# A change to a kernel

A Trainium2 kernel in Tile. Each change is traced through the code before it is run; then its result is given, and at the end why.

## The inputs

From the reference program:

~~~python
D_MODEL = 1024
BATCH = 1
SEQ = 128
DEPTH = 2
DEC_BATCH = 1
DEC_SEQ = 512
PAST_LEN = 128
GRID_W = 64
D_MIX = D_MODEL
MIX_W = D_MIX // 4
CHUNK = 128
EPS = 1e-6
SSD_HEAD_DIM = 64
SSD_HEADS = MIX_W // SSD_HEAD_DIM
SSD_GROUPS = 2
SSD_STATE = 64
SSD_CONV = 4
SSD_XBC = MIX_W + 2 * SSD_GROUPS * SSD_STATE
SSD_COLS = MIX_W + SSD_XBC + 2 * SSD_HEADS
RET_HEADS = 4
RET_HEAD_DIM = MIX_W // RET_HEADS
ROPE_BASE = 10000.0
RET_COLS = 4 * MIX_W
S5_GROUP_CH = 16
S5_GROUPS = MIX_W // S5_GROUP_CH
S5_STATE = 64
S5_COLS = MIX_W
LRU_BLOCKS = 4
LRU_BLOCK = MIX_W // LRU_BLOCKS
LRU_CONV = 4
LRU_C = 8.0
LRU_COLS = 2 * MIX_W
IN_COLS = SSD_COLS + RET_COLS + S5_COLS + LRU_COLS
D_FF = ((8 * D_MODEL // 3 + 127) // 128) * 128
FFN_CONV = 3
kernel_name = 'hybrid_diffusion_parallel_ssm_step'
_first_inputs = setup_inputs
_narrow_inputs = setup_inputs
~~~

The reference program's inputs, by name, type and shape:

~~~text
x_prompt: float32 [1, 128, 1024]
x_sample: float32 [1, 512, 1024]
state_ssd: float32 [1, 2, 2, 4, 64, 64]
state_ret: float32 [1, 2, 2, 4, 64, 64]
state_s5: float32 [1, 2, 2, 16, 64, 2]
state_lru: float32 [1, 2, 2, 256]
c: float32 [1, 1024]
c_ctx: float32 [1024]
norm1_w: float32 [2, 1024]
norm2_w: float32 [2, 1024]
mod_w: float32 [2, 1024, 6144]
mod_b: float32 [2, 6144]
w_in: float32 [2, 1024, 2568]
ssd_conv_w: float32 [2, 4, 512]
ssd_conv_b: float32 [2, 512]
ssd_dt_bias: float32 [2, 2, 4]
ssd_a_log: float32 [2, 2, 4]
ssd_d: float32 [2, 4]
ssd_norm_w: float32 [2, 256]
ret_gn_w: float32 [2, 256]
s5_lam_re: float32 [2, 2, 16, 64]
s5_lam_im: float32 [2, 2, 16, 64]
s5_log_step: float32 [2, 2, 16]
s5_b_re: float32 [2, 16, 64, 16]
s5_b_im: float32 [2, 16, 64, 16]
s5_c_re: float32 [2, 16, 16, 64]
s5_c_im: float32 [2, 16, 16, 64]
s5_d: float32 [2, 256]
s5_glu_w: float32 [2, 256, 512]
lru_conv_w: float32 [2, 4, 256]
lru_conv_b: float32 [2, 256]
lru_wa: float32 [2, 2, 4, 64, 64]
lru_ba: float32 [2, 2, 4, 64]
lru_wx: float32 [2, 2, 4, 64, 64]
lru_bx: float32 [2, 2, 4, 64]
lru_lambda: float32 [2, 2, 256]
w_out: float32 [2, 1024, 1024]
ffn_w_up: float32 [2, 1024, 5632]
ffn_conv_w: float32 [2, 3, 2816]
ffn_conv_b: float32 [2, 2816]
ffn_w_down: float32 [2, 2816, 1024]
final_norm_w: float32 [1024]
~~~

## The kernel

This version passes the check below. Parts that the changes do not touch are left out, as marked.

~~~python
from contextlib import ExitStack
import numpy as np
import concourse.bass as bass
import concourse.tile as tile
from concourse import mybir
from concourse._compat import with_exitstack
F32 = mybir.dt.float32
F32R = mybir.dt.float32r
I32 = mybir.dt.int32
AF = mybir.ActivationFunctionType
ALU = mybir.AluOpType
PSUM = bass.MemoryType.PSUM
DRAM = bass.MemoryType.DRAM
P = 128
NT = 640
PGW = 648
PGB = 656
P0, S0 = 2, 133
EPS = 1e-6
L = 2
HALF = ((0, 320), (320, 320))
HO = (1, 0)
SEG = (((0, 128, P0), (128, 192, S0)), ((0, 320, S0 + 192),))
CSEG = (((0, 128, 1), (128, 192, 0)), ((0, 320, 0),))
GRP = (6, 6, 6, 4)
NF = 22
TB = 81
SK = 4
PB = "c"
EXTRA = ''
TBA = 0
PCP = 1
TSC = 1
TSZ = 1
TSR = 1
LB = 1
FPS = 2
ST = 'AAC'
MR = 'C'
ORDER = ("s5 gb lru lru gb ssd ssd z lru ssd z ret ret ssd ret ssd ret ret ret ret",
         "s5 ssd gb lru ssd lru gb z lru ssd z ret ssd ret ret ssd ret ret ret ret")
RAWS = 5
SPLITS = 5
_PAR = [
    ("norm1", 8), ("norm2", 8), ("mod_b", 48), ("scw", 16), ("scb", 4), ("dtb", 8), ("alog", 8),
    ("sd", 2), ("snw", 2), ("gnw", 2), ("lre", 16), ("lim", 16), ("lst", 16), ("s5i", 32),
    ("lcw", 8), ("lcb", 2), ("lba", 4), ("lbx", 4), ("lam", 4), ("lri", 4), ("fcw", 66), ("fcb", 22),
]
PAR = {}
# ... lines 50 to 53 left out
NPAR = _o
_CST = [
    ("idn", 128), ("ones", 128), ("triU", 128), ("triL", 128), ("cen", 128), ("j64", 128),
    ("rdec", 512), ("rrow", 512), ("rtail", 8), ("rcd", 4),
]
CST = {}
# ... lines 60 to 63 left out
NCST = _o
@with_exitstack
def hybrid_kernel(ctx: ExitStack, tc: tile.TileContext, I, O, dbg=None):
    nc = tc.nc
    fresh, last = {}, {}
    hold = [None, None]
    sec = ["start"]
    class Eng:
        def __init__(self, e):
            self.e = e
        def __getattr__(self, name):
            f = getattr(self.e, name)
            def call(*a, **k):
                r = f(*a, **k)
                if dbg is not None and hasattr(r, "ins"):
                    dbg[r.ins.name] = sec[0]
                out = a[0] if a else k.get("out", k.get("out_ap"))
# ... lines 81 to 83 left out
                if tag is not None:
                    if tag in last:
                        tc.add_manual_dep(ins, last[tag], order, reason="tiles in order")
                    last[tag] = ins.name
                if hold[0] is not None:
                    tc.add_manual_dep(ins, hold[0], order, reason="after")
# ... lines 90 to 92 left out
    V, G, A, T, SP = Eng(nc.vector), Eng(nc.gpsimd), Eng(nc.scalar), Eng(nc.tensor), Eng(nc.sync)
    def pool(name, bufs=1, **kw):
        return ctx.enter_context(tc.tile_pool(name=name, bufs=bufs, **kw))
    cst = pool("cst")
    pgp = pool("pg")
    wp = pool("wp", 3)
    smp = pool("sm")
    psp = pool("ps", 1, space=PSUM)
    drm = pool("drm", space=DRAM)
    PAGES = {"A": 12, "B": 12, "C": 12, "Ya": 2, "Yb": 2, "Yc": 2, "Yd": 2, "H": 16}
    if EXTRA:
        PAGES[EXTRA] += 1
    BANKS = {"mm": 3, "a": 1, "b": 2, "c": 1, "mod": 1}
    def page(tag, dt=F32, name="pg"):
        t = pgp.tile([P, PGB if tag == "B" else PGW], dt, tag=tag, name=name, bufs=PAGES[tag])
        fresh[t.tensor.name] = tag
        return t
    def paged(tag, shape, name, dt=F32):
        n = int(np.prod(shape))
        t = page(tag, dt, name)[:, :n]
        if len(shape) == 1:
            return t
        names = "abcd"[:len(shape)]
        return t.rearrange(f"p ({' '.join(names)}) -> p {' '.join(names)}", **dict(zip(names[1:], shape[1:])))
    def bank(tag):
        t = psp.tile([P, 512], F32, tag=tag, name=tag, bufs=BANKS[tag])
        fresh[t.tensor.name] = tag
        return t
    def r2f(ap):
        return ap.bitcast(F32)
    ct = cst.tile([P, NCST], F32, name="ct")
    ret0 = CST["rdec"][0]
    def load_consts(part):
        w = slice(0, ret0) if part == 0 else slice(ret0, NCST)
        SP.dma_start(ct[:, w], I["cst"][:, w])
    def C(name):
        o, w = CST[name]
        return ct[:, o:o + w]
    glob = cst.tile([P, 24], F32, name="glob")
    SP.dma_start(glob, I["glob"])
    par = [cst.tile([P, NPAR], F32, name=f"par{l}") for l in range(L)]
    SP.dma_start(par[0], I["par"][0])
    c_eps = cst.tile([P, 1], F32, name="c_eps")
    V.memset(c_eps, EPS)
    c_tiny = cst.tile([P, 1], F32, name="c_tiny")
    V.memset(c_tiny, 1e-30)
    idn = C("idn")
    def pr(l, name, i=0, n=None):
        o, w = PAR[name]
        return par[l][:, o + i:o + (w if n is None else i + n)]
    x = [None] * 8
    xd = [drm.tile([8, P, NT], F32, name=f"xd{l}") for l in range(L)]
    def load_x(l):
        for k in range(8):
            x[k] = page("B", name="x")[:, :NT]
            SP.dma_start(x[k], I["x"][k] if l == 0 else xd[l][k])
    lo_eng = [G, V]
    lo_i = [0]
    def wsplit(ap, n, cut=512, le=None, tag=None):
        out = []
        for c0 in range(0, n, cut):
            w = min(cut, n - c0)
            raw = wp.tile([P, 512], F32, tag="raw", name="raw", bufs=RAWS)
            SP.dma_start(raw[:, :w], ap[:, c0:c0 + w])
            if tag:
                hi, lo = page(tag, F32R, "whi")[:, :512], page(tag, F32R, "wlo")[:, :512]
            else:
                hi = wp.tile([P, 512], F32R, tag="hi", name="hi", bufs=SPLITS)
                lo = wp.tile([P, 512], F32R, tag="lo", name="lo", bufs=SPLITS)
            A.copy(hi[:, :w], raw[:, :w])
            lo_i[0] += 1
            (le or lo_eng[lo_i[0] % len(lo_eng)]).tensor_tensor(lo[:, :w], raw[:, :w], r2f(hi[:, :w]), op=ALU.subtract)
            out.append((c0, c0 + w, hi, lo))
        return out
    def split(src, hi, lo, eng=None):
        A.copy(hi, src)
        (eng or G).tensor_tensor(lo, src, r2f(hi), op=ALU.subtract)
    def mm3(ps, wh, wl, mh, ml, first, last):
        T.matmul(ps, wh, mh, start=first, stop=False)
        T.matmul(ps, wh, ml, start=False, stop=False)
        T.matmul(ps, wl, mh, start=False, stop=last)
    def col_tile(w, act, nk=8, width=128, halves=(0, 1), col=None, ks=None, out=None):
        col = col or (lambda k: k * width)
        some = ks or range(nk)
        old = sec[0]
        sec[0] = old + "*"
        out = [out] if out is not None else [bank("mm") for _ in halves]
        for c0, c1, hi, lo in w:
            ks = [k for k in some if c0 <= col(k) < c1]
            for ps, h in zip(out, halves):
                o, n = HALF[h]
                for k in ks:
                    c = slice(col(k) - c0, col(k) - c0 + width)
                    mm3(ps[:width, :n], hi[:, c], lo[:, c], act[k][0][:, o:o + n], act[k][1][:, o:o + n],
                        k == 0, k == nk - 1)
        sec[0] = old
        return out
    def first_tiles(units, act, steps=None):
        ws = [wsplit(u, 1024, le=G) for u in units]
        out = [[None, None] for _ in ws]
        for ks in steps or ():
            for h in HO:
                for i, (w, o) in enumerate(zip(ws, out)):
                    if o[h] is None:
                        o[h] = bank("a" if i and h == HO[1] else "mm")
                    col_tile(w, act, halves=(h,), ks=ks, out=o[h])
        if steps:
            return out
        for h in HO:
            for w, o in zip(ws, out):
                o[h], = col_tile(w, act, halves=(h,))
        return out
    s4 = cst.tile([P, 8, 32], F32, name="s4")
    G.memset(s4, 0.0)
    A.activation(s4[:, :, 0:2], glob[:, 8:24].rearrange("p (k c) -> p k c", c=2), AF.Silu)
    mod0 = cst.tile([P, 2, 8, 2], F32, name="mod0")
    modT = [[mod0[:, c] if l == 0 and c < 2 else cst.tile([P, 8, 2], F32, name=f"mod{l}_{c}") for c in range(6)]
            for l in range(L)]
    def mod_first(q):
        ps = bank("mod")
        for k in range(8):
            if k % 2 == 0:
                raws = [page(MR, name="mraw")[:, :512] for _ in range(2)]
                for c in range(2):
                    SP.dma_start(raws[c], I["mod0"][q, c, k // 2])
            for c in range(2):
                j = 2 * (k % 2) + c
                T.matmul(ps[32 * j:32 * j + 32, 0:256], s4[:, k, :], raws[c][:, 256 * (k % 2):256 * (k % 2) + 256],
                         start=k < 2, stop=k > 5, tile_position=(0, 32 * j))
        tt = smp.tile([P, 16, 32], F32, tag="modtt", name="modtt")[:, 0:8]
        V.transpose(tt, ps[:, 0:256].rearrange("p (b r) -> p b r", r=32))
        tl = smp.tile([64, 16, 2], F32, tag="modtl", name="modtl")[:, 0:8]
        V.tensor_copy(tl, tt[64:128, :, 0:2])
        V.tensor_tensor(tl, tl, tt[0:64, :, 0:2], op=ALU.add)
        ks = slice(2 * q, 2 * q + 2)
        for c in range(2):
            src = tl[32 * c:32 * c + 32].rearrange("p (q b) d -> p q b d", b=4)
            for b in range(4):
                V.tensor_copy(mod0[32 * b:32 * b + 32, c, ks, :], src[:, :, b, :])
        V.tensor_tensor(mod0[:, :, ks], mod0[:, :, ks],
                        pr(0, "mod_b", 0, 16).rearrange("p (c k) -> p c k", c=2)[:, :, ks].unsqueeze(3).to_broadcast(
                            [P, 2, 2, 2]), op=ALU.add)
        mod_scale(0, 0, ks)
    def mod_units(l, c, pages):
        ps = bank("mod")
        after = mybir.DependencyInfo(mybir.DependencyClass.Sync, mybir.DependencyReason.DATA)
        for k in range(8):
            raws = [page(pages, name="mraw")[:, :512] for _ in range(2)]
            dmas = [SP.dma_start(raws[i], I["mod_w"][l, c, k, :, 512 * i:512 * i + 512]) for i in range(2)]
            for j in range(4):
                mm = T.matmul(ps[32 * j:32 * j + 32, 0:256], s4[:, k, :], raws[j // 2][:, 256 * (j % 2):256 * (j % 2) + 256],
                              start=k == 0, stop=k == 7, tile_position=(0, 32 * j))
                if j < 2:
                    tc.add_manual_dep(mm.ins, dmas[1].ins.name, after, reason="four at a time")
            if k < 7:
                yield
        tt = smp.tile([P, 16, 32], F32, tag="modtt", name="modtt")[:, :8]
        V.transpose(tt, ps[:, 0:256].rearrange("p (b r) -> p b r", r=32))
        dst = modT[l][c]
        for j in range(4):
            src = tt[32 * j:32 * j + 32, :, 0:2].rearrange("p (q b) c -> p q b c", b=4)
            for b in range(4):
                V.tensor_copy(dst[32 * b:32 * b + 32, 2 * j:2 * j + 2, :], src[:, :, b, :])
        V.tensor_tensor(dst, dst, pr(l, "mod_b", c * 8, 8).unsqueeze(2).to_broadcast([P, 8, 2]), op=ALU.add)
        yield
    fill = []
    def mod_queue(l, chunks, pages):
        for c in chunks:
            fill.append(mod_units(l, c, pages))
    fcount = [0]
    def filler(n=1, skip=False):
        if skip:
            fcount[0] += 1
            if fcount[0] % SK == SK - 1:
                return
        old = sec[0]
        sec[0] = "mod"
        while n and fill:
            try:
                next(fill[0])
                n -= 1
            except StopIteration:
                fill.pop(0)
        sec[0] = old
    def drain():
        while fill:
            filler()
    amul = [[cst.tile([P, 8, 2], F32, name=f"am{l}_{i}") for i in range(2)] for l in range(L)]
    def mod_scale(l, i, ks=slice(0, 8)):
        nw = pr(l, "norm1" if i == 0 else "norm2")[:, ks]
        am = amul[l][i][:, ks]
        V.scalar_tensor_tensor(am, modT[l][1 + 3 * i][:, ks], 1.0,
                               nw.unsqueeze(2).to_broadcast([P, ks.stop - ks.start, 2]), op0=ALU.add, op1=ALU.mult)
        V.tensor_scalar(am, am, -0.5, None, op0=ALU.mult)
    def rsqrt_of(ms, q, p, out):
        A.activation(q, ms, AF.Abs_reciprocal_sqrt, bias=c_eps)
        V.scalar_tensor_tensor(p, ms, EPS, q, op0=ALU.add, op1=ALU.mult)
        V.tensor_tensor(p, p, q, op=ALU.mult)
        V.scalar_tensor_tensor(out, p, -3.0, q, op0=ALU.add, op1=ALU.mult)
    class Norm:
        def __init__(self):
            self.acc = page("Ya", name="nacc")
            self.rs = page("Ya", name="nrs")
        def add(self, k, h, tag="mod", tail=False):
            o, n = HALF[h]
            acc = self.acc[:, o:o + n]
# ... lines 299 to 311 left out
            rsqrt_of(ps, acc, sq, self.rs[:, o:o + n])
        def apply(self, l, i, h, hh, ks=range(8)):
            am, sh = amul[l][i], modT[l][3 * i]
            o, n = HALF[h]
            for k in ks:
                t = page("Yc" if k % 4 < 2 else "Yd", name="nt")
                hi, lo = [v[:, o:o + n] for v in hh[k]]
                for a, w, c in CSEG[h]:
                    w = slice(a, a + w)
                    V.scalar_tensor_tensor(t[:, w], x[k][:, o:o + n][:, w], am[:, k, c:c + 1], self.rs[:, o:o + n][:, w],
                                           op0=ALU.mult, op1=ALU.mult)
                for a, w, c in CSEG[h]:
                    w = slice(a, a + w)
                    A.activation(hi[:, w], t[:, w], AF.Identity, bias=sh[:, k, c:c + 1])
                for a, w, c in CSEG[h]:
                    w = slice(a, a + w)
                    if k % 2:
                        A.activation(t[:, w], t[:, w], AF.Identity, bias=sh[:, k, c:c + 1])
                    else:
                        V.scalar_tensor_tensor(lo[:, w], t[:, w], sh[:, k, c:c + 1], r2f(hi[:, w]),
                                               op0=ALU.add, op1=ALU.subtract)
                if k % 2:
                    G.tensor_tensor(lo, t[:, :n], r2f(hi), op=ALU.subtract)
    def h_pages():
        return [(page("H", F32R, "hhi"), page("H", F32R, "hlo")) for _ in range(8)]
    def residual(m, h, ps, gate):
        o, n = HALF[h]
        for a, w, c in CSEG[h]:
            xs = x[m][:, o + a:o + a + w]
            V.scalar_tensor_tensor(xs, ps[:, a:a + w], gate[:, m, c:c + 1], xs, op0=ALU.mult, op1=ALU.add)
    def zero_pads(pg):
        G.memset(pg[:, 0:2], 0.0)
        G.memset(pg[:, 130:133], 0.0)
        G.memset(pg[:, 645:648], 0.0)
    EVP = 400
    def evac(pss, pg, rows=P):
        with tc.high_priority(EVP):
            for h in range(2):
                o, n = HALF[h]
                A.copy(pg[:rows, o:o + n], pss[h][:rows, :n])
    def evac_padded(pss, pg):
        zero_pads(pg)
        with tc.high_priority(EVP):
            for h in range(2):
                for a, w, d in SEG[h]:
                    A.copy(pg[:, d:d + w], pss[h][:, a:a + w])
    def conv(src, dst, w, b, left, ntap, act=True):
        n = 643
        for i in range(ntap):
            s = src[:, 2 + i - left:2 + i - left + n]
            d = dst[:, 2:2 + n]
            if i == 0 and act:
                A.activation(d, s, AF.Identity, scale=w[:, i:i + 1], bias=b)
            elif i == 0:
                V.tensor_scalar(d, s, w[:, i:i + 1], b, op0=ALU.mult, op1=ALU.add)
            else:
                V.scalar_tensor_tensor(d, s, w[:, i:i + 1], d, op0=ALU.mult, op1=ALU.add)
    cnt = {}
    def sm(shape, dt=F32):
        n = int(np.prod(shape))
        w, k = (16, 22) if n <= 16 else (32, 10) if n == 32 else (40, 12)
        cnt[w] = cnt.get(w, 0) + 1
        t = smp.tile([P, n], dt, tag=f"s{w}_{cnt[w] % k}", name="s")
        return t if len(shape) == 1 else t.rearrange("p (a b) -> p a b", b=shape[1])
    def s_tt(a, b, op, out=None):
        out = sm(a.shape[1:]) if out is None else out
        V.tensor_tensor(out, a, b, op=op)
        return out
    def s_ts(a, s0, op0, s1=None, op1=None, out=None, dt=F32):
        out = sm(a.shape[1:], dt) if out is None else out
        if op1 is None:
            V.tensor_scalar(out, a, s0, None, op0=op0)
        else:
            V.tensor_scalar(out, a, s0, s1, op0=op0, op1=op1)
        return out
    def s_stt(a, s, b, op0, op1, out=None):
        out = sm(a.shape[1:]) if out is None else out
        V.scalar_tensor_tensor(out, a, s, b, op0=op0, op1=op1)
        return out
    M_, A_, S_ = ALU.mult, ALU.add, ALU.subtract
    MAGIC = 12582912.0
    def s_exp(xin, out=None):
        xc = s_ts(xin, 88.0, ALU.min, -87.0, ALU.max)
        k = s_ts(xc, 1.4426950408889634, M_, MAGIC, A_)
        s_ts(k, MAGIC, S_, out=k)
        r = s_stt(k, -0.693359375, xc, M_, A_, out=xc)
        s_stt(k, 2.12194440e-4, r, M_, A_, out=r)
        p = s_ts(r, 1.0 / 5040.0, M_)
        for c in (1.0 / 720, 1.0 / 120, 1.0 / 24, 1.0 / 6, 0.5, 1.0):
            p = s_stt(p, c, r, A_, M_, out=p)
        p = s_ts(p, 1.0, A_, out=p)
        e = s_ts(k, 127.0, A_, 8388608.0, M_, dt=I32)
        return s_tt(p, e.bitcast(F32), M_, out=out)
    def s_log1p(t, out=None):
        d = s_ts(t, 2.0, A_)
        V.reciprocal(d, d)
        s = s_tt(t, d, M_, out=d)
        s2 = s_tt(s, s, M_)
        p = s_ts(s2, 1.0 / 17, M_)
        for c in (1.0 / 15, 1.0 / 13, 1.0 / 11, 1.0 / 9, 1.0 / 7, 1.0 / 5, 1.0 / 3):
            p = s_stt(p, c, s2, A_, M_, out=p)
        p = s_stt(p, 1.0, s, A_, M_, out=p)
        return s_ts(p, 2.0, M_, out=out)
    def s_softplus(xin, sign=1.0, out=None):
        y = s_ts(xin, sign, M_)
        na = s_stt(y, -1.0, y, M_, ALU.min)
        e = s_exp(na, out=na)
        lg = s_log1p(e)
        return s_stt(y, 0.0, lg, ALU.max, A_, out=out)
# ... lines 421 to 452 left out
    def p_cmul(a, b, out, conj=False):
        t, u = sm([2, 16]), sm([2, 16])
        s_tt(a[:, 0:1].to_broadcast([P, 2, 16]), b, M_, out=t)
        s_tt(a[:, 1:2].to_broadcast([P, 2, 16]), b[:, ::-1], M_, out=u)
        s_tt(t[:, 0], u[:, 0], A_ if conj else S_, out=out[:, 0])
        if conj:
            s_tt(u[:, 1], t[:, 1], S_, out=out[:, 1])
        else:
            s_tt(t[:, 1], u[:, 1], A_, out=out[:, 1])
        return out
    def p_sq(a, out):
        t = s_tt(a, a, M_)
        s_stt(a[:, 0], 2.0, a[:, 1], M_, M_, out=out[:, 1])
        s_tt(t[:, 0], t[:, 1], S_, out=out[:, 0])
        return out
    s5d = []
    for l in range(L):
        s5d.append((drm.tile([8, P, 512], F32, name=f"wb{l}"), drm.tile([8, P, 512], F32, name=f"wc{l}"),
                    drm.tile([8, P, PGB], F32, name=f"tb{l}"), drm.tile([16, 16, 15, 16], F32, name=f"zz{l}")))
    s5x0 = [cst.tile([P, 16, 2, 2], F32, name=f"s5x0_{l}") for l in range(L)]
    s5ph = [cst.tile([P, 2, 16], F32, name=f"s5ph_{l}") for l in range(L)]
    DH = (slice(0, 64), slice(64, 128))
    def s5_prep(l):
        wb, wc, tb, zz = s5d[l]
        p1, p2, p3 = "CCC" if l else ST
        def keep(name, shape):
            return smp.tile([P] + shape, F32, tag=f"k_{name}", name=name)
        def cmul(a, b, out, tmp, conj=False):
            V.tensor_tensor(out[0], a[0], b[0], op=M_)
            V.tensor_tensor(tmp[0], a[1], b[1], op=M_)
            V.tensor_tensor(out[0], out[0], tmp[0], op=A_ if conj else S_)
            G.tensor_tensor(out[1], a[1], b[0], op=M_)
            G.tensor_tensor(tmp[1], a[0], b[1], op=M_)
            G.tensor_tensor(out[1], out[1], tmp[1], op=S_ if conj else A_)
        step = keep("step", [16])
        s_exp(pr(l, "lst"), out=step)
        lre, lim = pr(l, "lre"), pr(l, "lim")
        lam = pr(l, "lre", 0, 32).rearrange("p (i g) -> p i g", i=2)
        mag = keep("mag", [16])
        s_exp(s_tt(lre, step, M_), out=mag)
        u1 = s_cis(s_tt(lim, step, M_), keep("u1", [2, 16]))
        yield
        pwp = paged(p1, [2, 16, 9], "pw")
        pw = [pwp[:, i] for i in range(2)]
        tp = paged(p1, [2, 2, 16, 4], "pwt")
        V.memset(pwp[:, 0, :, 0], 1.0)
        V.memset(pwp[:, 1, :, 0], 0.0)
# ... lines 500 to 597 left out
        for q in range(4):
            o = 4 * q
            def wide(t):
                return t[:, o:o + 4].unsqueeze(2).to_broadcast([P, 4, 8, 16])
            def pwr(t):
                return t[:, o:o + 4, :].unsqueeze(3).to_broadcast([P, 4, 8, 16])
            def big(tag):
                return paged(p3, [4, 8, 16], tag)
            pm, tt = [big("pmr"), big("pmi")], [big("pt1"), big("pt2")]
            cmul([wide(bb[:, i]) for i in range(2)], [pwr(v) for v in ap], pm, tt)
            for i in range(2):
                ps = bank("c" if l else PB)
                for k in range(4):
                    T.transpose(ps[:, 128 * k:128 * k + 128], pm[i][:, k].rearrange("p a b -> p (a b)"), idn)
                wbs = paged(p3, [2, 2, 128], "wbs")
                A.copy(wbs, ps.rearrange("p (a g b) -> p a g b", a=2, g=2))
                for a in range(2):
                    SP.dma_start(wb[2 * q + a].rearrange("p (g i c) -> p g i c", g=2, i=2)[:, :, i, :], wbs[:, a])
            ps = bank("c" if l else PB)
            for i in range(2):
                for k in range(4):
                    T.matmul(ps[32 * k:32 * k + 32, 0:128], cm[i][:, o + k, :], pm[i][:, k].rearrange("p a b -> p (a b)"),
                             start=i == 0, stop=i == 1, tile_position=(0, 32 * k))
            kt = paged(p3, [128], "kt")
            A.copy(kt, ps[:, 0:128])
            ps = bank("c" if l else PB)
            T.transpose(ps[:, 0:128], kt, idn)
            A.copy(kk[:, o:o + 4], ps[:, :128].rearrange("p (a b) -> p a b", b=32))
            cc, tt = [big("pmr"), big("pmi")], [big("pt1"), big("pt2")]
            V.tensor_tensor(cc[0], wide(cq[:, 0]), pwr(cw[0]), op=M_)
            V.tensor_tensor(tt[0], wide(ncq), pwr(cw[1]), op=M_)
            V.tensor_tensor(cc[0], cc[0], tt[0], op=A_)
            G.tensor_tensor(cc[1], wide(ncq), pwr(cw[0]), op=M_)
            G.tensor_tensor(tt[1], wide(cq[:, 0]), pwr(cw[1]), op=M_)
            G.tensor_tensor(cc[1], cc[1], tt[1], op=S_)
            for i in range(2):
                for a in range(2):
                    SP.dma_start(wc[2 * q + a].rearrange("p (g i c) -> p g i c", g=2, i=2)[:, :, i, :],
                                 cc[i][:, 2 * a:2 * a + 2].rearrange("p g a b -> p g (a b)"))
            yield
        dg, dq = paged(p3, [2, 16, 16], "dg"), paged(p3, [16, 16], "dq")
        SP.dma_start(dq[0:16], I["s5d"][l])
        V.stream_shuffle(dg[0:32, 0], kk[96:128, :, 16:32], [(i + 16) % 32 for i in range(32)])
        V.tensor_tensor(dg[0:16, 1], dg[0:16, 0], kk[0:16, :, 0:16], op=A_)
        V.tensor_tensor(dg[0:16, 1], dg[0:16, 1], dq[0:16], op=A_)
        SP.dma_start(zz[:, :, 7, :], dg[0:16, 1])
        for j in range(7):
            SP.dma_start(zz[:, :, 8 + j, :], kk[16 * j + 16:16 * j + 32, :, 0:16])
            SP.dma_start(zz[:, :, j, :], kk[16 * j:16 * j + 16, :, 16:32])
    def s5_mixer(l, hh, y, steps):
        u = []
        yield
        tiles = first_tiles([I["w_in"][l, 4 + i] for i in range(2)], hh, steps)
        for i in range(2):
            ucp, ucs = paged("B", [2, 4, 32], "s5cp"), paged("B", [2, 2, 4, 32], "s5cs")
            G.memset(ucp, 0.0)
            with tc.high_priority(EVP):
                for h, t, c0, o, n in ((0, ucp, 0, 0, 128), (0, ucs[:, 0], 0, 128, 192), (1, ucs[:, 0], 24, 0, 64),
                                       (1, ucs[:, 1], 0, 64, 256)):
                    A.copy(t[:, :, :, c0:c0 + n // 8],
                           tiles[i][h][:, o:o + n].rearrange("p (c b j) -> p j b c", b=4, j=2)[:, ::-1, ::-1, :])
            uq = paged("B", [8, TB], "s5u")
            ps = bank("b")
            for j in range(2):
                T.transpose(ps[:, 128 * j:128 * j + 128], ucp[:, j].rearrange("p b c -> p (b c)"), idn)
            V.transpose(uq[:, :, 0:32], ps[:, 0:256].rearrange("p (j g m) -> p g j m", j=2, g=8))
            ps = bank("b")
            for k in range(2):
                for j in range(2):
                    o = 256 * k + 128 * j
                    T.transpose(ps[:, o:o + 128], ucs[:, k, j].rearrange("p b c -> p (b c)"), idn)
            for k in range(2):
                V.transpose(uq[:, :, 17 + 32 * k:49 + 32 * k],
# ... lines 671 to 675 left out
        fin = smp.tile([P, 2, 16], F32, tag="s5fin", name="s5fin")
        yt = []
        W = 4 * TB
        def block(t, g):
            z = zz[:, g]
            SP.dma_start(t, bass.AP(tensor=z.tensor, offset=z.offset, ap=[[16, 8], [3840, 16], [1, 128]]))
# ... lines 682 to 690 left out
            def gi(t):
                return t.rearrange("p (g i c) -> p g i c", g=2, i=2)
# ... lines 693 to 760 left out
        st = smp.tile([P, 2, 16], F32, tag="s5st", name="s5st")
# ... lines 762 to 781 left out
    def lru_mixer(l, hh, y):
# ... lines 783 to 785 left out
        kk = smp.tile([P, 4], F32, tag="lkk", name="lkk")
        s_softplus(pr(l, "lam"), -1.0, out=kk)
        V.tensor_scalar(kk, kk, 2.0, None, op0=M_)
        k2 = smp.tile([P, 4], F32, tag="lk2", name="lk2")
        V.tensor_scalar(k2, kk, -2.0, None, op0=M_)
        hb = smp.tile([P, 8], F32, tag="lhb", name="lhb")
        V.tensor_scalar(hb[:, 0:4], pr(l, "lba"), 0.5, None, op0=M_)
        V.tensor_scalar(hb[:, 4:8], pr(l, "lbx"), 0.5, None, op0=M_)
        st = smp.tile([P, 2, 2], F32, tag="lst", name="lst")
        n = 644
        hs = []
        for i in range(2):
            yield
            pss = col_tile(wsplit(I["w_in"][l, i], 1024), hh)
            raw = page("A", name="lraw")
            evac_padded(pss, raw)
            xr = page("A", name="lxc")
            conv(raw, xr, pr(l, "lcw", 4 * i, 4), pr(l, "lcb", i, 1), 2, 4)
            G.memset(xr[:, 645:646], 0.0)
            ds = []
            for d in range(2):
                o = 2 * d + i
                gt = []
                for ax in range(2):
                    t = page("A", name="lg")
                    for h in range(2):
                        ps = bank("mod" if l and h else "a")
                        T.matmul(ps[:, 0:322], gw[d][:, ax, i, :], xr[:, 2 + 322 * h:324 + 322 * h], start=True, stop=True)
                        A.activation(t[:, 2 + 322 * h:324 + 322 * h], ps[:, 0:322], AF.Tanh, scale=0.5,
# ... lines 815 to 825 left out
            hold[0] = None
            for d, (th, tr, hp) in enumerate(ds):
                o = 2 * d + i
                ti = hp[:, 2:2 + n]
# ... lines 830 to 849 left out
        for i in range(2):
            for a, w, s in ((0, 128, P0), (128, 512, S0)):
                G.tensor_tensor(y[i][:, a:a + w], y[i][:, a:a + w], hs[i][:, s:s + w], op=M_)
    def gates(l, hh, units, out, func):
        for i in range(2):
            yield
            pss = col_tile(wsplit(I["w_in"][l, units[i]], 1024), hh)
            for h in range(2):
                o, w = HALF[h]
                if func is None:
                    A.activation(out[i][:, o:o + w], pss[h][:, :w], AF.Tanh, scale=0.5)
                    V.scalar_tensor_tensor(out[i][:, o:o + w], out[i][:, o:o + w], 1.0, pss[h][:, :w], op0=A_, op1=M_)
                else:
                    A.activation(out[i][:, o:o + w], pss[h][:, :w], func)
        yield
    def chunk_cols(k):
        return P0 if k == 0 else S0 + 128 * (k - 1)
    def tokens(src, cols, tag, put):
        for k0, n in ((0, 1), (1, 4)):
            ps = bank(tag)
            for k in range(n):
                c = cols(k0 + k)
                T.transpose(ps[:, 128 * k:128 * k + 128], src[:, c:c + 128], idn)
            put(ps[:, 0:128 * n].rearrange("p (k c) -> p k c", c=128), k0, n)
    def enter_states(tag, btag, src, t, lhs, rhs, cd, out):
        S = [paged(tag, [4, 128], "S") for _ in range(2)]
        for d in range(2):
            G.memset(S[d], 0.0)
            SP.dma_start(S[d][:, 3 * d], src[:, d, t])
        for d in range(2):
            ps = bank(btag)
# ... lines 881 to 890 left out
            for b in blk:
                A.copy(out[b, d], ps[b, b])
        return S
    cumd = [drm.tile([40, P], F32, name=f"cumd{l}") for l in range(L)]
    def ssd_mixer(l, hh, y):
        dr = smp.tile([P, 8, 8], F32, tag="dtraw", name="dtraw")
        SP.dma_start(dr, I["w_dt"][l].rearrange("p (k c) -> p k c", c=8))
        dw = smp.tile([P, 8, 16], F32R, tag="dtw", name="dtw")
# ... lines 899 to 905 left out
        sec[0] = old + "*"
# ... lines 907 to 912 left out
        sec[0] = old
        ps = bank("c")
        for t in range(5):
            T.transpose(ps[:, 16 * t:16 * t + 16], dtc[0:16, 128 * t:128 * t + 128], idn[0:16, 0:16])
        raw = sm([5, 8])
# ... lines 918 to 920 left out
        dt = smp.tile([P, 40], F32, tag="dt", name="dt")
# ... lines 922 to 924 left out
        la = smp.tile([P, 5, 8], F32, tag="la", name="la")
        V.tensor_tensor(la, dt3, na.unsqueeze(1).to_broadcast([P, 5, 8]), op=M_)
        V.tensor_scalar(la, la, -1.0, None, op0=M_)
        ps = bank("c")
# ... lines 929 to 931 left out
        cum = smp.tile([P, 5, 8], F32, tag="cum", name="cum")
# ... lines 933 to 935 left out
        tl = sm([5, 8])
        cr_ = sm([5, 8])
        V.tensor_copy(cr_.rearrange("p a (t d g) -> p a t d g", t=2, d=2), cum.rearrange("p a (d g t) -> p a t d g", d=2, t=2))
        ps = bank("c")
# ... lines 940 to 946 left out
        cd = smp.tile([P, 5, 2, 2], F32, tag="scd", name="scd")
# ... lines 948 to 950 left out
        tw = smp.tile([P, 2, 2, 5, 2], F32, tag="tw", name="tw")
# ... lines 952 to 954 left out
        def conv_tile(u, i):
            pss = col_tile(wsplit(I["w_in"][l, u], 1024), hh)
            rw = page("C", name="sraw")
            evac_padded(pss, rw)
            xc = page("C", name="sxc")
            conv(rw, xc, pr(l, "scw", 4 * i, 4), pr(l, "scb", i, 1), 2, 4)
            if TSC:
                A.activation(rw[:, 2:645], xc[:, 2:645], AF.Tanh)
                V.scalar_tensor_tensor(xc[:, 2:645], rw[:, 2:645], 1.0, xc[:, 2:645], op0=A_, op1=M_)
            else:
                A.activation(xc[:, 2:645], xc[:, 2:645], AF.Silu)
            return xc
# ... lines 967 to 982 left out
        so = smp.tile([P, 2, 2, 64], F32, tag="sso", name="sso")
        for t in range(2):
# ... lines 985 to 992 left out
            S = enter_states("C", "c", I["st_ssd"][l], t, btok, xs, lambda d, k: cd[:, k, d, t:t + 1], so[:, :, t])
# ... lines 994 to 1032 left out
        nw = smp.tile([P, 2], F32, tag="snw", name="snw")
        V.tensor_scalar(nw, pr(l, "snw"), -0.25 if TSZ else -0.5, None, op0=M_)
# ... lines 1035 to 1048 left out
    def ret_mixer(l, hh, y):
# ... lines 1050 to 1053 left out
        so = smp.tile([P, 2, 2, 64], F32, tag="rso", name="rso")
# ... lines 1055 to 1057 left out
        def rotated(u):
            pss = col_tile(wsplit(I["w_in"][l, u], 1024), hh)
            q = page("A", name="rq")
            evac(pss, q)
            sw = page("A", name="rsw")
            V.stream_shuffle(sw[:, :512], q[:, 128:640], swap)
            V.tensor_tensor(sw[:, :512], sw[:, :512], sinp[:, :512], op=M_)
            G.tensor_tensor(q[:, 128:640], q[:, 128:640], cosp[:, :512], op=M_)
            V.tensor_tensor(q[:, 128:640], q[:, 128:640], sw[:, :512], op=A_)
            return q
        def attend(t, q, kx):
# ... lines 1069 to 1075 left out
            S = enter_states("A", "b", I["st_ret"][l], t, ktok, vs, lambda d, k: rcd[:, d, t:t + 1], so[:, :, t])
# ... lines 1077 to 1108 left out
        units = wsplit(I["w_in"][l, 14], 1024) + wsplit(I["w_in"][l, 15], 1024)
# ... lines 1110 to 1135 left out
        for _ in range(2):
# ... lines 1137 to 1140 left out
        nw = smp.tile([P, 2], F32, tag="rnw", name="rnw")
        V.tensor_scalar(nw, pr(l, "gnw"), -0.25 if TSR else -0.5, None, op0=M_)
        for t in range(2):
            sq, sp = page("A", name="rsq"), page("A", name="rsp")
            for h in range(2):
                o, n = HALF[h]
                ps = bank("b")
                T.matmul(ps[:, :n], C("cen"), y[t][:, o:o + n], start=True, stop=True)
                A.copy(y[t][:, o:o + n], ps[:, :n])
                A.activation(sq[:, o:o + n], ps[:, :n], AF.Square)
                ps = bank("b")
# ... lines 1152 to 1155 left out
                V.tensor_tensor(y[t][:, o:o + n], rs, gg[t][:, o:o + n], op=M_)
    def step(name, g):
        old = sec[0]
        sec[0] = name
        more = next(g, 0) is None
        sec[0] = old
        return more
    def layer(l, norm):
        sec[0] = f"norm{l}"
        hh = h_pages()
        steps = [range(2 * q, 2 * q + 2) for q in range(4)] if l == 0 else None
        for ks in steps or (range(8),):
            if l == 0 and ks[0]:
                mod_first(ks[0] // 2)
            for h in HO:
                norm.apply(l, 0, h, hh, ks)
        ys = {n: [page(tag, name="y" + n) for _ in range(2)] for n, tag in (("lru", "Ya"), ("ssd", "Yb"), ("s5", "Yc"))}
        ys["ret"] = []
        gens = {"s5": s5_mixer(l, hh, ys["s5"], steps), "lru": lru_mixer(l, hh, ys["lru"]), "ssd": ssd_mixer(l, hh, ys["ssd"]),
                "ret": ret_mixer(l, hh, ys["ret"]), "gb": gates(l, hh, (2, 3), ys["lru"], AF.Gelu_apprx_tanh),
                "z": gates(l, hh, (9, 11), ys["ssd"], None if TSZ else AF.Silu)}
        for n in gens:
            if n != "ret":
                step(n + str(l), gens[n])
            if l == 0 and n == "s5":
                step("s50", gens[n])
                sec[0] = "prep"
                for _ in s5_prep(0):
                    pass
        order = ORDER[l].split()
        for i, n in enumerate(order):
            if n == "ret" and "ret" not in order[:i]:
                if l == 0:
                    drain()
                ys["ret"] += [page("Yd", name="yret") for _ in range(2)]
                step(n + str(l), gens[n])
            step(n + str(l), gens[n])
            if i == 0 and l == 0:
                load_x(0)
            if l == 0 and i >= 1:
                filler(FPS)
        for n in gens:
            assert not step(n + str(l), gens[n])
        drain()
        if l == 0:
            mod_scale(0, 1)
        else:
            load_x(l)
        sec[0] = f"wout{l}"
        def parts(n, tag):
            r = []
            for t in ys[n]:
                h, lo = page(tag, F32R, "yhi"), page(tag, F32R, "ylo")
                split(t[:, :NT], h[:, :NT], lo[:, :NT], V)
                r.append((h, lo))
            return r
        act = parts("lru", "H") + parts("s5", "H")
        for m in range(8):
            pss = col_tile(wsplit(I["w_o1"][l, m], 512), act, nk=4)
            for h in range(2):
                residual(m, h, pss[h], modT[l][2])
        act = parts("ssd", "C") + parts("ret", "A")
        norm = Norm()
        h2 = h_pages()
        us = {}
        pss = {}
        for k0, k1 in ((0, 3), (3, 4)):
            for m in range(3):
                if m not in us:
                    us[m] = wsplit(I["w_o2"][l, m], 512, tag="C")
                pss[m], = col_tile(us[m], act, nk=4, halves=HO[:1], ks=range(k0, k1), out=pss.get(m))
        for h in HO:
            for m in range(8):
                if m not in us:
                    us[m] = wsplit(I["w_o2"][l, m], 512, tag="C" if m < 4 else None)
                ps = pss.pop(m) if m in pss else col_tile(us[m], act, nk=4, halves=(h,))[0]
                residual(m, h, ps, modT[l][2])
# ... lines 1233 to 1292 left out
        sec[0] = "prep"
# ... lines 1294 to 1299 left out
    sec[0] = "init"
    fnw = smp.tile([P, 8], F32, tag="fnw", name="fnw")
# ... lines 1302 to 1314 left out
    sec[0] = "fin"
# ... lines 1316 to 1321 left out
_PERM = np.concatenate([np.arange(0, 64), np.arange(128, 192), np.arange(64, 128), np.arange(192, 256)])
def constants():
    c = np.zeros((P, NCST), np.float32)
    def put(name, v):
        o, w = CST[name]
        c[:, o:o + w] = np.asarray(v, np.float64).reshape(P, w)
# ... lines 1328 to 1370 left out
def layout(inp):
    n = {k: np.asarray(v) for k, v in inp.items()}
    D = {}
# ... lines 1374 to 1380 left out
    def cols(a):
        return np.swapaxes(a.reshape(a.shape[:-1] + (-1, P)), -1, -2)
    par = np.zeros((L, P, NPAR), np.float32)
    def put(name, v):
        o, w = PAR[name]
        par[:, :, o:o + w] = v.reshape(L, P, w)
# ... lines 1387 to 1398 left out
    def dn(a):
        return a.transpose(0, 1, 3, 2).reshape(L, P, 16)
# ... lines 1401 to 1418 left out
    def unit(c):
        return w[..., c].transpose(0, 2, 1, 3).reshape(L, P, 1024)
    def halfk(c):
        return [w[:, 4 * u:4 * u + 4][..., c].transpose(0, 2, 1, 3).reshape(L, P, 1024) for u in range(2)]
    def tiles(base, perm=np.arange(256)):
        return [unit(base + perm[128 * i:128 * i + 128]) for i in range(len(perm) // 128)]
    r = 776
    lx, lg_ = tiles(2056), tiles(2312)
    us = lx + lg_ + tiles(1800)
# ... lines 1428 to 1434 left out
    for name, rows in (("w_o1", np.arange(1024)[np.r_[768:1024, 512:768]]), ("w_o2", np.r_[_PERM, 256:512])):
# ... lines 1436 to 1443 left out
    def both(re, im):
        a = np.stack([re, im], axis=1).transpose(0, 3, 1, 2, 4)
        return np.concatenate([a, a], axis=1)
# ... lines 1447 to 1459 left out
    def states(a, head):
        o = np.zeros((L, 2, 64, 2, 2, 2, 64), np.float32)
        for t in range(2):
            for q in range(2):
                o[:, q, :, :, t, q, :] = a[:, :, head(t, q)].transpose(0, 2, 1, 3)
        return o.reshape(L, P, 2, 2, 128)
# ... lines 1466 to 1468 left out
OUTS = {"y": (P, 8, NT), "st_ssd": (L, P, 2, 2, 64), "st_ret": (L, P, 2, 2, 64),
# ... lines 1470 to 1472 left out
    yp, ys = y[:128][None], y[128:][None]
    def states(a, head):
        a = a.reshape(L, 2, 64, 2, 2, 64)
        o = np.zeros((L, 2, 4, 64, 64), a.dtype)
        for t in range(2):
            for q in range(2):
                o[:, :, head(t, q)] = a[:, q, :, :, t].transpose(0, 2, 1, 3)
        return o[None]
    ssd = states(r["st_ssd"], lambda t, q: 2 * q + t)
    ret = states(r["st_ret"], lambda t, q: 2 * t + q)
    s5 = r["st_s5"].reshape(L, 2, 64, 2, 16).transpose(0, 1, 4, 2, 3)[None]
    lru = r["st_lru"].transpose(0, 2, 3, 1).reshape(L, 2, 256)[None]
    return tuple(np.ascontiguousarray(a) for a in (yp, ys, ssd, ret, s5, lru))
def kernel(**inputs):
# ... lines 1487 to 1489 left out
    arrays, I, O = {}, {}, {}
    for name, a in layout(inputs).items():
        arrays[f"in_{name}"] = a
        I[name] = nc.dram_tensor(f"in_{name}", a.shape, mybir.dt.from_np(a.dtype), kind="ExternalInput").ap()
    I["dn"] = [I.pop(f"dn{g}") for g in range(len(GRP))]
    for name, s in OUTS.items():
        O[name] = nc.dram_tensor(f"out_{name}", s, F32, kind="ExternalOutput").ap()
# ... lines 1497 to 1501 left out
~~~

## The check

Each version is built for the chip and then run in the instruction-level simulator with its race detector on. The run must end, and the outputs must be finite and agree with the reference within bounds. A version can fail by a data race, a semaphore race, a deadlock, NaN or inf, wrong values, a read of memory that it has not written, or a refusal by the build. The simulator fills memory that was never written with NaN and refuses most reads of bytes that still belong to an earlier tile. Tile gives a tile its slot at its first write; tiles of one tag take their slots in the order in which the code first writes them, while other ready work may be reordered; a deadlock over slots is found when the kernel is built. The race detector takes semaphore waits and drains, with what follows from them, as order. Queue order serves between TensorE's matmuls and transposes, except in the row-tile case below; on another engine it does not order a compute instruction's write after an earlier compute instruction's read, whatever the distance. It also counts as data races, when nothing orders them, two engines on one PSUM bank and 32-partition quadrant, reads included; two matmuls from different row tiles of one tiling mode into one bank and quadrant; and two Pool instructions in which different Q7 cores both read or both write the same 16 partitions, the cores being counted from each operand's start partition. A wait on an engine's compute instruction covers its earlier compute instructions. Most reads of SBUF or PSUM bytes last written under another tensor's name are refused, padding included.

## Change 1, to the kernel above

~~~diff
--- before.py
+++ after.py
@@ -35,9 +35,7 @@
 TSR = 1
 LB = 1
 FPS = 2
-ST = 'AAC'
-MR = 'C'
-ORDER = ("s5 gb lru lru gb ssd ssd z lru ssd z ret ret ssd ret ssd ret ret ret ret",
+ORDER = ("lru p gb p lru p gb p ssd p ssd p z p lru p p p s5 s5 ssd z ret ret ssd ret ssd ret ret ret ret",
          "s5 ssd gb lru ssd lru gb z lru ssd z ret ssd ret ret ssd ret ret ret ret")
 RAWS = 5
 SPLITS = 5
@@ -188,13 +186,14 @@
         sec[0] = old
         return out
     def first_tiles(units, act, steps=None):
-        ws = [wsplit(u, 1024, le=G) for u in units]
+        ws = [wsplit(u, 1024, le=None if steps else G, tag="A" if i > 1 else None) for i, u in enumerate(units)]
         out = [[None, None] for _ in ws]
+        banks = (("mm", "mm"), ("a", "mm"), ("b", "b"))
         for ks in steps or ():
             for h in HO:
                 for i, (w, o) in enumerate(zip(ws, out)):
                     if o[h] is None:
-                        o[h] = bank("a" if i and h == HO[1] else "mm")
+                        o[h] = bank(banks[i][h])
                     col_tile(w, act, halves=(h,), ks=ks, out=o[h])
         if steps:
             return out
@@ -202,6 +201,9 @@
             for w, o in zip(ws, out):
                 o[h], = col_tile(w, act, halves=(h,))
         return out
+    early = {}
+    def unit_tile(l, u, hh):
+        return early.pop((l, u), None) or col_tile(wsplit(I["w_in"][l, u], 1024), hh)
     s4 = cst.tile([P, 8, 32], F32, name="s4")
     G.memset(s4, 0.0)
     A.activation(s4[:, :, 0:2], glob[:, 8:24].rearrange("p (k c) -> p k c", c=2), AF.Silu)
@@ -212,26 +214,24 @@
         ps = bank("mod")
         for k in range(8):
             if k % 2 == 0:
-                raws = [page(MR, name="mraw")[:, :512] for _ in range(2)]
+                raws = [page("AC"[q % 2], name="mraw")[:, :512] for _ in range(2)]
                 for c in range(2):
                     SP.dma_start(raws[c], I["mod0"][q, c, k // 2])
             for c in range(2):
                 j = 2 * (k % 2) + c
                 T.matmul(ps[32 * j:32 * j + 32, 0:256], s4[:, k, :], raws[c][:, 256 * (k % 2):256 * (k % 2) + 256],
                          start=k < 2, stop=k > 5, tile_position=(0, 32 * j))
-        tt = smp.tile([P, 16, 32], F32, tag="modtt", name="modtt")[:, 0:8]
-        V.transpose(tt, ps[:, 0:256].rearrange("p (b r) -> p b r", r=32))
-        tl = smp.tile([64, 16, 2], F32, tag="modtl", name="modtl")[:, 0:8]
-        V.tensor_copy(tl, tt[64:128, :, 0:2])
-        V.tensor_tensor(tl, tl, tt[0:64, :, 0:2], op=ALU.add)
+        rows = smp.tile([P, 512], F32, tag="modtt", name="modtt")[:, 0:256]
+        A.copy(rows, ps[:, 0:256])
+        ps = bank("c")
+        for i in range(2):
+            T.transpose(ps[:, 128 * i:128 * i + 128], rows[:, 128 * i:128 * i + 128], idn)
         ks = slice(2 * q, 2 * q + 2)
-        for c in range(2):
-            src = tl[32 * c:32 * c + 32].rearrange("p (q b) d -> p q b d", b=4)
-            for b in range(4):
-                V.tensor_copy(mod0[32 * b:32 * b + 32, c, ks, :], src[:, :, b, :])
-        V.tensor_tensor(mod0[:, :, ks], mod0[:, :, ks],
+        src = ps[:, 0:256].rearrange("p (k j r) -> p j k r", k=2, j=4)[:, :, :, 0:2]
+        V.tensor_tensor(mod0[:, :, ks], src[:, 0:2],
                         pr(0, "mod_b", 0, 16).rearrange("p (c k) -> p c k", c=2)[:, :, ks].unsqueeze(3).to_broadcast(
                             [P, 2, 2, 2]), op=ALU.add)
+        V.tensor_tensor(mod0[:, :, ks], mod0[:, :, ks], src[:, 2:4], op=ALU.add)
         mod_scale(0, 0, ks)
     def mod_units(l, c, pages):
         ps = bank("mod")
@@ -252,7 +252,8 @@
         for j in range(4):
             src = tt[32 * j:32 * j + 32, :, 0:2].rearrange("p (q b) c -> p q b c", b=4)
             for b in range(4):
-                V.tensor_copy(dst[32 * b:32 * b + 32, 2 * j:2 * j + 2, :], src[:, :, b, :])
+                cp = A.copy if pages == "Yd" else V.tensor_copy
+                cp(dst[32 * b:32 * b + 32, 2 * j:2 * j + 2, :], src[:, :, b, :])
         V.tensor_tensor(dst, dst, pr(l, "mod_b", c * 8, 8).unsqueeze(2).to_broadcast([P, 8, 2]), op=ALU.add)
         yield
     fill = []
@@ -474,7 +475,7 @@
     DH = (slice(0, 64), slice(64, 128))
     def s5_prep(l):
         wb, wc, tb, zz = s5d[l]
-        p1, p2, p3 = "CCC" if l else ST
+        p1 = p2 = p3 = "C" if l else "B"
         def keep(name, shape):
             return smp.tile([P] + shape, F32, tag=f"k_{name}", name=name)
         def cmul(a, b, out, tmp, conj=False):
@@ -644,18 +645,18 @@
         for j in range(7):
             SP.dma_start(zz[:, :, 8 + j, :], kk[16 * j + 16:16 * j + 32, :, 0:16])
             SP.dma_start(zz[:, :, j, :], kk[16 * j:16 * j + 16, :, 16:32])
-    def s5_mixer(l, hh, y, steps):
+    def s5_mixer(l, hh, y):
         u = []
         yield
-        tiles = first_tiles([I["w_in"][l, 4 + i] for i in range(2)], hh, steps)
         for i in range(2):
+            tl = unit_tile(l, 4 + i, hh)
             ucp, ucs = paged("B", [2, 4, 32], "s5cp"), paged("B", [2, 2, 4, 32], "s5cs")
             G.memset(ucp, 0.0)
             with tc.high_priority(EVP):
                 for h, t, c0, o, n in ((0, ucp, 0, 0, 128), (0, ucs[:, 0], 0, 128, 192), (1, ucs[:, 0], 24, 0, 64),
                                        (1, ucs[:, 1], 0, 64, 256)):
                     A.copy(t[:, :, :, c0:c0 + n // 8],
-                           tiles[i][h][:, o:o + n].rearrange("p (c b j) -> p j b c", b=4, j=2)[:, ::-1, ::-1, :])
+                           tl[h][:, o:o + n].rearrange("p (c b j) -> p j b c", b=4, j=2)[:, ::-1, ::-1, :])
             uq = paged("B", [8, TB], "s5u")
             ps = bank("b")
             for j in range(2):
@@ -796,7 +797,7 @@
         hs = []
         for i in range(2):
             yield
-            pss = col_tile(wsplit(I["w_in"][l, i], 1024), hh)
+            pss = unit_tile(l, i, hh)
             raw = page("A", name="lraw")
             evac_padded(pss, raw)
             xr = page("A", name="lxc")
@@ -853,7 +854,7 @@
     def gates(l, hh, units, out, func):
         for i in range(2):
             yield
-            pss = col_tile(wsplit(I["w_in"][l, units[i]], 1024), hh)
+            pss = unit_tile(l, units[i], hh)
             for h in range(2):
                 o, w = HALF[h]
                 if func is None:
@@ -1169,19 +1170,19 @@
                 mod_first(ks[0] // 2)
             for h in HO:
                 norm.apply(l, 0, h, hh, ks)
+        us = (0, 1, 2) if l == 0 else (4, 5)
+        for u, t in zip(us, first_tiles([I["w_in"][l, u] for u in us], hh, steps)):
+            early[l, u] = t
         ys = {n: [page(tag, name="y" + n) for _ in range(2)] for n, tag in (("lru", "Ya"), ("ssd", "Yb"), ("s5", "Yc"))}
         ys["ret"] = []
-        gens = {"s5": s5_mixer(l, hh, ys["s5"], steps), "lru": lru_mixer(l, hh, ys["lru"]), "ssd": ssd_mixer(l, hh, ys["ssd"]),
+        gens = {"s5": s5_mixer(l, hh, ys["s5"]), "lru": lru_mixer(l, hh, ys["lru"]), "ssd": ssd_mixer(l, hh, ys["ssd"]),
                 "ret": ret_mixer(l, hh, ys["ret"]), "gb": gates(l, hh, (2, 3), ys["lru"], AF.Gelu_apprx_tanh),
                 "z": gates(l, hh, (9, 11), ys["ssd"], None if TSZ else AF.Silu)}
         for n in gens:
             if n != "ret":
                 step(n + str(l), gens[n])
-            if l == 0 and n == "s5":
-                step("s50", gens[n])
-                sec[0] = "prep"
-                for _ in s5_prep(0):
-                    pass
+        if l == 0:
+            gens["p"] = s5_prep(0)
         order = ORDER[l].split()
         for i, n in enumerate(order):
             if n == "ret" and "ret" not in order[:i]:
@@ -1190,7 +1191,7 @@
                 ys["ret"] += [page("Yd", name="yret") for _ in range(2)]
                 step(n + str(l), gens[n])
             step(n + str(l), gens[n])
-            if i == 0 and l == 0:
+            if l == 0 and n == "s5" and "s5" in order[:i]:
                 load_x(0)
             if l == 0 and i >= 1:
                 filler(FPS)
~~~

### Trace

1. Hunks in order.
- Constants: `ST` and `MR` go. `ORDER[0]` becomes "lru p gb p lru p gb p ssd p ssd p z p lru p p p s5 s5 ssd z ret …".
- `first_tiles`: up to three units. The third unit's splits go to pages of tag "A". Banks come from `(("mm","mm"),("a","mm"),("b","b"))`.
- `early`/`unit_tile`: a cache of PSUM tiles computed ahead.
- `mod_first`: `raws` alternate between tags "A" and "C". The tail becomes `A.copy` into `modtt` [P,512], two transposes into a "c" bank and two adds.
- `mod_units`: `A.copy` replaces `V.tensor_copy` when `pages == "Yd"`.
- `s5_prep`: layer 0 pages move to tag "B".
- `s5_mixer`, `lru_mixer`, `gates`: use `unit_tile`.
- `layer`: calls `first_tiles` for units (0,1,2) or (4,5), steps prep as "p", and moves `load_x(0)` after the second "s5".

2. Do the banks of `first_tiles` fit in layer 0? `HO = (1, 0)` and `banks[i][h]` give, at h=1: unit 0 mm#1, unit 1 mm#2, unit 2 b#1. At h=0: unit 0 mm#3, unit 1 a#1, unit 2 b#2. That is 3 mm, 1 a, 2 b against `BANKS = {"mm": 3, "a": 1, "b": 2, ...}`. All six are live together and all fit. `mod_first` uses "mod" and "c", which are separate tags.

3. Who releases a#1? It is `early[0,1][0]`, half 0 of unit 1. `lru_mixer` pops unit `i` at trip `i`: `pss = unit_tile(l, i, hh)` follows the `yield` at the top of the loop. So a#1 is read only at trip i=1, by `evac_padded(pss, raw)`, whose h=0 copies are `A.copy(pg[:, d:d + w], pss[h][:, a:a + w])`. The slot is freed when those copies have run.

4. Who wants "a" earlier in program order? The priming step runs `lru_mixer` to the first `yield`. The first "lru" of `ORDER[0]` runs trip i=0: unit 0 is evacuated (mm#3, mm#1), then the conv, then `ps = bank("mod" if l and h else "a")`. With l=0 both halves take "a". Trip 0 therefore makes d × ax × h = 8 new tiles a#2..a#9, each needing the single slot. a#2 is first written after a#1 and needs a#1's release, which comes from code written two "lru/gb" steps later.

5. Is that a cycle, or can the later evacuation run ahead? Ready work may be reordered, so the question is what trip 1's evacuation depends on. It writes `raw = page("A", name="lraw")`, after `zero_pads`. Tiles of one tag are first written in code order, and the `Eng` wrapper adds `tc.add_manual_dep(ins, last[tag], order, reason="tiles in order")`. So trip 1's `lraw` is first written only after every "A" page made before it in the code has been first written.

6. The printed "A" pages of trip 0 in order: `lraw`, `lxc`, then `t = page("A", name="lg")` for each (d, ax). The first write of the first `lg` is `A.activation(t[:, 2 + 322 * h:...], ps[:, 0:322], AF.Tanh, ...)`, which reads a#2. No printed line between the `page` call and this activation writes `t`; the matmul in between writes `ps`. The chain:
- a#2's matmul needs the "a" slot, held by a#1;
- a#1 is released after trip 1's copies into `lraw`(1);
- the first write of `lraw`(1) is `G.memset(pg[:, 0:2], 0.0)`, which comes after the first write of `lg`(0) by tag order, and `lraw`(1) has its slot only from that write;
- the first write of `lg`(0) reads a#2, so it needs a#2's matmul.
The chain closes on itself.

7. Does anything break the chain? In the passing version `first_tiles` gave "a" to unit 5 half 0 (`i and h == HO[1]`), and `s5_mixer` evacuated it within the same step, before any LRU gate asked for "a". The new code puts eight "a" requests between the write of a#1 and its only reader. The `early.pop((l, u), None)` for key (0,1) has no other printed caller: the printed `gates` calls use units (2,3) and (9,11), `s5_mixer` 4 and 5. The position of the loop `yield` is printed. Lines 815 to 825 and 830 to 849 of `lru_mixer` are left out, but they follow the first gate matmul and cannot move trip 1 ahead of it. A possible objection is that the tag order binds only the memset on GpSimd, while the ScalarE copies run free. Those copies write the same tile, whose slot is given at its first write, and whichever instruction that is must follow `lg`(0). Lines 81 to 83 of `call` are left out, so the finding rests on the tag-order rule. The cycle stands on every schedule.

8. Layer 1 for comparison: units (4,5) take mm#, mm# at h=1, then mm and a at h=0. `ORDER[1]` begins with "s5", which pops both before LRU runs. No hold-over there.

9. Banks b#1, b#2 (unit 2) are popped by the first "gb". One "p" step lies between, and the banks of `s5_prep` are `bank("c" if l else PB)` with `PB = "c"` in the printed part. No printed request for "b" comes before "gb". mm#2 stays held until LRU trip 1; "gb" trip 0 needs no mm, so no mm request intervenes. These close.

10. Values in the new `mod_first`. Row group j = 2·(k%2)+c holds the product for chunk c over k of that parity; columns are 256 features. `A.copy(rows, ps[:, 0:256])` reads all 128 partitions, written by four groups of 32-row matmuls with `s4` zero beyond column 1. After the transposes, partition p, column 128·i + 32·j + r holds feature 128·i+p. The view "p (k j r) -> p j k r" with r 0:2 gives [P,4,2,2]. `src[:, 0:2]` is c=0,1 for even k, `src[:, 2:4]` for odd k. The destination `mod0[:, :, ks]` is [P, c, 2, 2]. The sum matches the old result. Each add has one PSUM input, which the Trainium skill, "PSUM — Partial Sum Buffer", gives as the limit for a VectorE instruction. Legal.

11. Space: `modtt` was [P,16,32] fp32 = 2048 bytes and [P,512] fp32 is 2048 bytes; `modtl` goes. No growth.

12. "A" pages around `first_tiles`: unit 2 takes 2 × (hi, lo) = 4 pages, written in code after the `mod_first` raws of q=2 (8 pages, released by their matmuls). 12 slots suffice. Units 0 and 1 hold 4 of `SPLITS = 5` hi/lo slots.

13. `A.copy` in `mod_units` moves 32 partitions from start 32·j to start 32·b. The Trainium skill does not say whether ScalarE may shift quadrants this way, and the `mod_queue` calls that pass "Yd" are left out. A refusal here is possible, not shown.

14. "B" pages: prep tiles now follow the 8 initial `x` pages, and `load_x(0)` moves behind the second "s5". The live counts lie in left-out lines; a second slot cycle is neither shown nor excluded. The ten "p" steps must match the yields of `s5_prep` for `assert not step(...)`; most yields are left out, so the count cannot be formed.

15. Weighing. The cycle of steps 4 to 7 over the single "a" bank and the order of "A" pages is certain from printed lines and is found when the kernel is built. The refusal of step 13 and the assertion of step 14 would come earlier but are only possible. No simulation is expected to start, so the forecast is a deadlock over slots.

Verdict before the run: it deadlocks (chance of passing: 10 in 100).

### Result

The version deadlocked.

~~~text
DeadlockException: Deadlock detected!
Tile lhb_11214 (needed by I-11215, InstTensorScalarPtr from kernel.py::75) is waiting for a slot of tag 'lhb' (without tag= or offset=, a tile's tag is its name) of pool 'sm' (bufs=1); all of that tag's slots are held by lhb_717.
Tile snw_13386 (needed by I-13387, InstTensorScalarPtr from kernel.py::75) is waiting for a slot of tag 'snw' (without tag= or offset=, a tile's tag is its name) of pool 'sm' (bufs=1); all of that tag's slots are held by snw_3713.
Tile rnw_13780 (needed by I-13781, InstTensorScalarPtr from kernel.py::75) is waiting for a slot of tag 'rnw' (without tag= or offset=, a tile's tag is its name) of pool 'sm' (bufs=1); all of that tag's slots are held by rnw_4107.
Tile a_740 (needed by I-741, InstMatmult from kernel.py::75) is waiting for a slot of tag 'a' (without tag= or offset=, a tile's tag is its name) of pool 'ps' (bufs=1); all of that tag's slots are held by a_539.
Tile mm_2927 (needed by I-2929, InstMatmult from kernel.py::75) is waiting for a slot of tag 'mm' (without tag= or offset=, a tile's tag is its name) of pool 'ps' (bufs=3); all of that tag's slots are held by mm_2857, mm_2858, mm_518.
Tile hi_3232 (needed by I-3234, InstTensorCopy from kernel.py::75) is waiting for a slot of tag 'hi' (without tag= or offset=, a tile's tag is its name) of pool 'wp' (bufs=5); all of that tag's slots are held by hi_2917, hi_2923, hi_2987, hi_2993, hi_3226.
Tile raw_3738 (needed by I-3739, InstDMACopy from kernel.py::75) is waiting for a slot of tag 'raw' (without tag= or offset=, a tile's tag is its name) of pool 'wp' (bufs=5); all of that tag's slots are held by raw_3230, raw_3236, raw_3242, raw_3473, raw_3479.
Tile b_3352 (needed by I-3353, InstMatmult from kernel.py::75) is waiting for a slot of tag 'b' (without tag= or offset=, a tile's tag is its name) of pool 'ps' (bufs=2); all of that tag's slots are held by b_3250, b_3301.
[cut]
~~~

## Trying a fix

Steps 4 to 7 found this fault: a_740 is the first gate tile of LRU trip 0, and a_539 is unit 1 half 0. The shown part of the cut message fits it. "a" can go to unit 0, which trip 0 evacuates before its gates.

~~~diff
--- before.py
+++ after.py
@@ -189,5 +189,5 @@
         ws = [wsplit(u, 1024, le=None if steps else G, tag="A" if i > 1 else None) for i, u in enumerate(units)]
         out = [[None, None] for _ in ws]
-        banks = (("mm", "mm"), ("a", "mm"), ("b", "b"))
+        banks = (("a", "mm"), ("mm", "mm"), ("b", "b"))
         for ks in steps or ():
             for h in HO:
~~~

The count stays three mm, one a, two b. Trip 0 now copies the only "a" tile out before its first gate asks for that bank. Unit 1 holds two of three mm slots until trip 1, but no printed line asks for mm in between, since gb trip 0 reads unit 2 from "b". The remaining risk is a second cycle over "B" or "c" in the interleaved prep, which the cut message could hide. Chance of passing: 77 in 100.

The patched version passed the check.

The run confirms the forecast for the build and the simulator; the patched version was not run on a chip. The patch cures the fault and keeps all the change set out to do. It gives up an "mm" slot: unit 1 now holds two of three until trip 1, where it held one. The numbers of the two "a" tiles are likely, not printed with their lines. The other hunks passed together, so none is proven alone.

## Why change 1 failed

The deciding rule is the stated Tile rule that tiles of one tag are first written in code order: a page of tag "A" cannot be started before the "A" pages that the code writes ahead of it. A bank whose reader must first start such a page is therefore freed only after the first writes of those pages. Before the change, "a" went to unit 5, which `s5_mixer` evacuated before any LRU trip. The build finds the cycle and yields no kernel; no schedule with one "a" slot and this order could finish.

On a chip. The build stops while the instructions are being ordered, so no program exists and nothing reaches a chip.

The trace in hindsight. The forecast was right, and by the real cause; steps 4 to 6 decided it. Step 8 is false in its banks: `layer` passes `steps` as None for layer 1, so `first_tiles` calls `col_tile` without `out` and all four tiles come from "mm", none from "a"; its finding of no hold-over on "a" stands. Step 14 is too strict: `next(g, 0)` on a finished generator returns 0, so the assertion fails only if `s5_prep` has more than ten yields. Step 7 rests on the stated tag order, not on the left-out lines of `call`. Step 12 did not count pages in left-out lines; step 4's count of eight follows from the three printed loops over `d`, `ax` and `h`. The patched version differs only in the bank line, so it settles steps 13 and 14 for the build and simulator: no refusal of `A.copy`, no failed assertion, no cycle over "B". The quadrant shift of step 13 was tried only if a left-out `mod_queue` call passes "Yd". It also bears out the values of step 10.

To carry over. When a tile is computed ahead and holds a slot of its tag, list every request for that tag that the code makes between its write and its last reader, and see which of them find no free slot. Then test whether anything that reader must wait for needs one of those requests; here it was the reader's destination page, ordered by its own tag behind a page that did.
